# A change to a kernel

A Trainium2 kernel in Tile. Each change is traced through the code before it is run; then its result is given, and at the end why.

## The inputs

From the reference program:

~~~python
D_MODEL = 1024
BATCH = 1
SEQ = 512
DEPTH = 2
GRID_W = 64
CTX_LEN = 256
HEAD_DIM = 128
A_HEADS = 4
A_KV_HEADS = 2
B_HEADS = 4
B_KV_HEADS = 2
Q_WIDTH = (A_HEADS + B_HEADS) * HEAD_DIM
KV_WIDTH = 2 * (A_KV_HEADS + B_KV_HEADS) * HEAD_DIM
BLOCK = 128
WINDOW = 128
ROPE_THETA = 10000.0
FNET_GROUPS = 4
D_FF = 2816
CONV_W = 3
N_MOD = 6
N_ATTN_LAYERS = (DEPTH + 1) // 2
N_FOURIER_LAYERS = DEPTH // 2
EPS = 1e-6
kernel_name = "hybrid_dit_attn_fnet_convffn"
F32 = jnp.float32
_drawn_inputs = setup_inputs
def setup_inputs(seed: int = 0) -> dict:
    key = jax.random.key(seed)
    ks = jax.random.split(key, 17)
    def nrm(k, shape, scale):
        return jax.random.normal(k, shape, F32) * scale
    return {
        "x": nrm(ks[0], (BATCH, SEQ, D_MODEL), 1.0),
        "c": nrm(ks[1], (BATCH, D_MODEL), 1.0),
        "ctx": nrm(ks[2], (BATCH, CTX_LEN, D_MODEL), 1.0),
        "c_ctx": nrm(ks[3], (D_MODEL,), 1.0),
        "mod_w": nrm(ks[4], (DEPTH, D_MODEL, N_MOD * D_MODEL), 0.5 * D_MODEL ** -0.5),
        "mod_b": nrm(ks[5], (DEPTH, N_MOD * D_MODEL), 0.02),
        "norm_g": 1.0 + nrm(ks[6], (DEPTH, 4, D_MODEL), 0.02),
        "attn_w_in": nrm(ks[7], (N_ATTN_LAYERS, D_MODEL, Q_WIDTH + KV_WIDTH), D_MODEL ** -0.5),
        "attn_w_out": nrm(ks[8], (N_ATTN_LAYERS, Q_WIDTH, D_MODEL), Q_WIDTH ** -0.5),
        "q_norm_g": 1.0 + nrm(ks[9], (N_ATTN_LAYERS, HEAD_DIM), 0.02),
        "k_norm_g": 1.0 + nrm(ks[10], (N_ATTN_LAYERS, HEAD_DIM), 0.02),
        "sink": nrm(ks[11], (N_ATTN_LAYERS, B_HEADS), 0.5),
        "fourier_w_out": nrm(ks[12], (N_FOURIER_LAYERS, D_MODEL, D_MODEL), D_MODEL ** -0.5),
        "ffn_w_up": nrm(ks[13], (DEPTH, D_MODEL, 2 * D_FF), D_MODEL ** -0.5),
        "ffn_conv_w": nrm(ks[14], (DEPTH, CONV_W, 2 * D_FF), CONV_W ** -0.5),
        "ffn_conv_b": nrm(ks[15], (DEPTH, 2 * D_FF), 0.02),
        "ffn_w_down": nrm(ks[16], (DEPTH, D_FF, D_MODEL), D_FF ** -0.5),
    }
def setup_inputs(seed=0):
    import zlib
    import numpy as np
    out = dict(_drawn_inputs(seed))
    spreads = {}
    factors = {'norm_g': 3.229, 'q_norm_g': 8.0, 'k_norm_g': 8.0, 'sink': 64.0, 'ffn_conv_b': 5.395}
    for name, (base, spread) in spreads.items():
        noise = np.random.default_rng([zlib.crc32(name.encode()), seed]).standard_normal(out[name].shape)
        drawn = base * np.exp(spread * noise) if base else spread * noise
        out[name] = __import__('jax').numpy.asarray(drawn.astype(out[name].dtype))
    for name, factor in factors.items():
        out[name] = (out[name] * factor).astype(out[name].dtype)
    return out
~~~

## The kernel

This version passes the check below. Parts that the changes do not touch are left out, as marked.

~~~python
import math
from contextlib import ExitStack, contextmanager
import numpy as np
import concourse.bass as bass
import concourse.tile as tile
from concourse import mybir
from concourse._compat import with_exitstack
F32 = mybir.dt.float32
F32R = mybir.dt.float32r
BF16 = mybir.dt.bfloat16
I32 = mybir.dt.int32
AF = mybir.ActivationFunctionType
ALU = mybir.AluOpType
AX = mybir.AxisListType
PSUM = bass.MemoryType.PSUM
P = 128
D = 1024
KC = D // P
T = 512
TT = T // P
HT = T // 2
TC = 256
NK = TC + T
DFF = 2816
NF = DFF // P
HALVES = [(0, 14), (14, 8)]
NSKEW = 5
EPS = 1e-6
SCALE = P ** -0.5
NEG = -1e30
C_C, C_CC, C_MB, C_NG, C_CW, C_CB = 0, 8, 16, 112, 176, 440
C_SINK, C_QG, C_KG, C_ALL = 528, 532, 660, 788
K_ID, K_SEL, K_ALL = 0, 128, 640
@with_exitstack
def kernel_body(ctx: ExitStack, tc: tile.TileContext, a):
    nc = tc.nc
    V, S, G, PE, SY = nc.vector, nc.scalar, nc.gpsimd, nc.tensor, nc.sync
    cnt = [0]
    nbufs = {}
    def mk(pool, shape, dt=F32, tag=None, bufs=1):
        cnt[0] += 1
        n = nbufs.setdefault((id(pool), tag), (pool, bufs))[1]
        return pool.tile(shape, dt, tag=tag, name=f"{tag}_{cnt[0]}", bufs=n)
    @contextmanager
    def later(n):
        p = tc.cur_priority
        tc.cur_priority = p + n
        yield
        tc.cur_priority = p
    def f(ap):
        return ap.bitcast(F32)
    def mm3(out, ah, al, bh, bl, start, stop):
        PE.matmul(out, lhsT=ah, rhs=bh, start=start, stop=False)
        PE.matmul(out, lhsT=ah, rhs=bl, start=False, stop=False)
        PE.matmul(out, lhsT=al, rhs=bh, start=False, stop=stop)
    def split(h, l, src):
        S.copy(out=h, in_=src)
        V.tensor_tensor(out=l, in0=src, in1=f(h), op=ALU.subtract)
    cp = ctx.enter_context(tc.tile_pool(name="cp", bufs=1))
    wp = ctx.enter_context(tc.tile_pool(name="wp", bufs=1))
    def raw(shape, src):
        t = mk(wp, shape, F32, "raw", 3)
        SY.dma_start(out=t, in_=src)
        return t
    def wpair(shape):
        return mk(wp, shape, F32R, "wh", 4), mk(wp, shape, F32R, "wl", 4)
    cols = mk(cp, [P, C_ALL], F32, "cols")
    SY.dma_start(out=cols, in_=a["cols"])
    con = mk(cp, [P, K_ALL], F32, "con")
    xT = mk(cp, [P, KC, T], F32, "xT")
    yT = mk(cp, [P, KC, T], F32, "yT")
    hh = mk(cp, [P, KC, T], F32R, "hh")
    hl = mk(cp, [P, KC, T], F32R, "hl")
    ident = con[:, K_ID:K_ID + P]
    ones32 = mk(cp, [P, 32], F32, "ones32")
    V.memset(ones32, 1.0)
    mods = mk(cp, [P, 2, 6, KC], F32, "mods")
    der = mk(cp, [P, 2, 4, KC], F32, "der")
    scol = mk(cp, [P, 2, KC], F32, "scol")
    def ng(l, i):
        return cols[:, C_NG + (l * 4 + i) * KC:C_NG + (l * 4 + i + 1) * KC]
    def rsqrt(y, v, t):
        V.tensor_scalar(out=t.bitcast(I32), in0=v.bitcast(I32), scalar1=1, scalar2=None, op0=ALU.logical_shift_right)
        V.tensor_scalar(out=y.bitcast(I32), in0=t.bitcast(I32), scalar1=-1.0, scalar2=float(0x5F3759DF),
                        op0=ALU.mult, op1=ALU.add)
        for _ in range(3):
            V.tensor_tensor(out=t, in0=y, in1=y, op=ALU.mult)
            V.scalar_tensor_tensor(out=t, in0=t, scalar=-0.5, in1=v, op0=ALU.mult, op1=ALU.mult)
            V.scalar_tensor_tensor(out=y, in0=t, scalar=1.5, in1=y, op0=ALU.add, op1=ALU.mult)
    def stat_add(ps, sq, n, first, last):
        w = n // 4
        for j in range(4):
            PE.matmul(ps[32 * j:32 * j + 32, :w], lhsT=ones32, rhs=sq[:, j * w:(j + 1) * w], start=first, stop=last)
    def stat_bcast(ps, pps, n):
        w = n // 4
        v = mk(cp, [P, HT // 4], F32, "st_v", 2)[:, :w]
        t = mk(cp, [P, HT // 4], F32, "st_t", 2)[:, :w]
        r = mk(cp, [P, HT // 4], F32, "st_r", 2)[:, :w]
        V.tensor_scalar(out=v, in0=ps[:, :w], scalar1=1.0 / D, scalar2=EPS, op0=ALU.mult, op1=ALU.add)
        rsqrt(r, v, t)
        R = mk(pps, [P, T], F32, "misc", 2)
        for j in range(4):
            PE.matmul(R[:, j * w:(j + 1) * w], lhsT=con[:, K_SEL + j * P:K_SEL + (j + 1) * P], rhs=r,
                      start=True, stop=True)
        Rs = mk(cp, [P, HT], F32, "Rs", 3)
        S.copy(out=Rs[:, :n], in_=R[:, :n])
        return Rs[:, :n]
    def mod_one(h, l, src, am, bm, R):
        n = src.shape[-1]
        t = mk(cp, [P, HT], F32, "md_t", 2)[:, :n]
        V.scalar_tensor_tensor(out=t, in0=src, scalar=am, in1=R, op0=ALU.mult, op1=ALU.mult)
        S.activation(out=h, in_=t, func=AF.Identity, bias=bm, scale=1.0)
        V.scalar_tensor_tensor(out=l, in0=t, scalar=bm, in1=f(h), op0=ALU.add, op1=ALU.subtract)
    halves = [slice(0, HT), slice(HT, T)]
    class YStat:
        def __init__(self):
            self.acc = mk(cp, [P, T], F32, "acc", 1)
            self.n = [0, 0]
        def add(self, pps, src, hs):
            sl = slice(hs[0] * HT, (hs[-1] + 1) * HT)
            n = self.n[hs[0]]
# ... lines 122 to 135 left out
                stat_add(self.ps[h], sq[:, halves[h]], HT, False, True)
    def boundary(ys, h, l, gi, pps, nxt=None, out=None):
        hs = halves[h]
        R = stat_bcast(ys.ps[h], pps, HT)
        ps = mk(pps, [P, T], F32, "misc", 2) if nxt else None
        for k in range(KC):
            t = mk(cp, [P, HT], F32, "md_t", 2)
            V.scalar_tensor_tensor(out=t, in0=yT[:, k, hs], scalar=der[:, l, gi, k:k + 1], in1=R, op0=ALU.mult,
                                   op1=ALU.mult)
            (G if k % 2 else V).tensor_tensor(out=xT[:, k, hs], in0=xT[:, k, hs], in1=t, op=ALU.add)
            if nxt:
                sq = mk(cp, [P, T], F32, "sq", 2)
                S.activation(out=sq[:, :HT], in_=xT[:, k, hs], func=AF.Square)
                stat_add(ps, sq, HT, k == 0, k == KC - 1)
            elif k % 2:
                SY.dma_start(out=out[:, k - 1:k + 1, hs], in_=xT[:, k - 1:k + 1, hs])
        if nxt:
            R = stat_bcast(ps, pps, HT)
            am, bm = nxt
            for k in range(KC):
                mod_one(hh[:, k, hs], hl[:, k, hs], xT[:, k, hs], am[:, k:k + 1], bm[:, k:k + 1], R)
    def gemv_jobs(jobs, pps):
        for l, v in jobs:
            acc = mk(cp, [P, D], F32, "gacc", 1)
            for kk in range(4):
                w = raw([P, 2, D], a["mod_r"][l * 6 + v - 2, kk])
                for i in range(2):
                    k = 2 * kk + i
                    if k == 0:
                        V.tensor_scalar(out=acc, in0=w[:, i, :], scalar1=scol[:, 0, k:k + 1], scalar2=None,
                                        op0=ALU.mult)
                    else:
                        V.scalar_tensor_tensor(out=acc, in0=w[:, i, :], scalar=scol[:, 0, k:k + 1], in1=acc,
                                               op0=ALU.mult, op1=ALU.add)
                yield
            ps = mk(pps, [P, T], F32, "misc", 2)
            for j in range(4):
                PE.matmul(ps[32 * j:32 * j + 32, :256], lhsT=ones32, rhs=acc[:, j * 256:(j + 1) * 256], start=True,
                          stop=True)
            rs = mk(cp, [P, T], F32, "sq", 2)
            S.copy(out=rs[:, :256], in_=ps[:, :256])
            tp = mk(pps, [P, T], F32, "misc", 2)
            for b in range(2):
                PE.transpose(out=tp[:, b * P:(b + 1) * P], in_=rs[:, b * P:(b + 1) * P], identity=ident)
            mo = C_MB + l * 48 + v * KC
            V.tensor_tensor(out=mods[:, l, v, :].rearrange("p (j b) -> p j b", b=2),
                            in0=tp[:, :256].rearrange("p (b j r) -> p j b r", b=2, r=32)[:, :, :, 0],
                            in1=cols[:, mo:mo + KC].rearrange("p (j b) -> p j b", b=2), op=ALU.add)
            if v in (1, 4):
                V.scalar_tensor_tensor(out=der[:, l, v // 2, :], in0=mods[:, l, v, :], scalar=1.0, in1=ng(l, v // 2),
                                       op0=ALU.add, op1=ALU.mult)
            elif v in (2, 5):
                V.tensor_tensor(out=der[:, l, v // 2 + (v == 5), :], in0=mods[:, l, v, :],
                                in1=ng(l, v // 2 + (v == 5)), op=ALU.mult)
            yield
    def pump(it, n=1):
        with later(400):
            for _ in range(n):
                next(it, None)
    gem0 = None
    with ExitStack() as es:
        ap = es.enter_context(tc.tile_pool(name="ap", bufs=1, reuse_waits="tile"))
        Q = yT.rearrange("p a b -> p (a b)").rearrange("p (t d) -> p t d", d=D)
        K = mk(ap, [P, 6, T], F32, "K")
        Vv = mk(ap, [P, 6, T], F32, "V")
        qsc = mk(ap, [P, 4, TT], F32, "qsc")
        maskb = mk(ap, [P, 2, P], BF16, "maskb")
        identb = mk(ap, [P, P], BF16, "identb")
        with ExitStack() as e1:
            pj = e1.enter_context(tc.tile_pool(name="pj", bufs=1, reuse_waits="tile"))
            pps = e1.enter_context(tc.tile_pool(name="pps", bufs=1, space=PSUM, reuse_waits="tile"))
            rope = mk(pj, [P, 2, TT, P], F32, "rope")
            cT = mk(pj, [P, KC, TC], F32, "cT")
            for k in range(0, KC, 2):
                SY.dma_start(out=xT[:, k:k + 2, :], in_=a["xT"][:, k:k + 2, :])
            SY.dma_start(out=con, in_=a["con"])
            S.activation(out=scol, in_=cols[:, C_C:C_C + 16].rearrange("p (a b) -> p a b", a=2), func=AF.Silu)
            spad = mk(pj, [P, KC, 32], F32, "spad")
            V.memset(spad, 0.0)
            V.tensor_copy(out=spad[:, :, 0:2], in_=scol.rearrange("p a b -> p b a"))
            modc = mk(pj, [P, KC, 2, 2], F32, "modc")
            derc = mk(pj, [P, KC, 2], F32, "derc")
            def mod_tile(c):
                w = raw([P, KC, 256], a["mod_s"][c])
                ps = mk(pps, [P, T], F32, "misc", 2)
                for k in range(KC):
                    j = k % 4
                    PE.matmul(ps[32 * j:32 * j + 32, :256], lhsT=spad[:, k, :], rhs=w[:, k, :], start=k < 4,
                              stop=k >= 4)
                rs = mk(cp, [P, T], F32, "sq", 2)[:, :256]
                S.copy(out=rs, in_=ps[:, :256])
                tp = mk(pps, [P, T], F32, "misc", 2)
                for b in range(2):
                    PE.transpose(out=tp[:, b * P:(b + 1) * P], in_=rs[:, b * P:(b + 1) * P], identity=ident)
                md = modc[:, c, :, :]
                V.reduce_sum(out=md, in_=tp[:, :256].rearrange("p (b j r) -> p b r j", b=2, r=32)[:, :, 0:2, :],
                             axis=AX.X)
                V.tensor_tensor(out=md, in0=md, in1=cols[:, C_MB:C_MB + 16].rearrange("p (v k) -> p k v", v=2)[
                    :, c, :].unsqueeze(2).to_broadcast([P, 2, 2]), op=ALU.add)
                V.tensor_scalar(out=derc[:, c, :], in0=md[:, 1, :], scalar1=1.0, scalar2=ng(0, 0)[:, c:c + 1],
                                op0=ALU.add, op1=ALU.mult)
            def x_stats(src, n):
                ps = mk(pps, [P, T], F32, "misc", 2)
                for k in range(KC):
                    sq = mk(cp, [P, T], F32, "sq", 2)
                    S.activation(out=sq[:, :n], in_=src[:, k, :], func=AF.Square)
                    stat_add(ps, sq, n, k == 0, k == KC - 1)
                return stat_bcast(ps, pps, n)
            ch = mk(pj, [P, KC, TC], F32R, "ch")
            cl = mk(pj, [P, KC, TC], F32R, "cl")
            tiles = [(hh, hl, t, 2 + t) for t in range(TT)] + [(ch, cl, t, t) for t in range(2)]
            acc = [mk(pps, [P, T], F32, "mm", 6) for _ in tiles]
            Rx = [x_stats(xT[:, :, s], HT) for s in halves]
            rw = None
            wk_ = []
            for c in range(KC):
                mod_tile(c)
                if c == 0:
                    SY.dma_start(out=cT, in_=a["cT"])
                    Rc = x_stats(cT, TC)
                if c % 2 == 0:
                    rw = raw([P, 2, T], a["w_kva"][c // 2])
                    wh, wl = wpair([P, 2, T])
                    split(wh, wl, rw)
                for s, R in zip(halves, Rx):
                    mod_one(hh[:, c, s], hl[:, c, s], xT[:, c, s], derc[:, c, 0:1], modc[:, c, 0, 0:1], R)
                mod_one(ch[:, c, :], cl[:, c, :], cT[:, c, :], derc[:, c, 1:2], modc[:, c, 0, 1:2], Rc)
                for ps, (sh, sl, t, b) in zip(acc, tiles):
                    tk = slice(t * P, (t + 1) * P)
                    mm3(ps, sh[:, c, tk], sl[:, c, tk], wh[:, c % 2, :], wl[:, c % 2, :], c == 0, c == KC - 1)
            SY.dma_start(out=rope, in_=a["rope"])
            mask = mk(cp, [P, HT], F32, "md_t", 2).rearrange("p (a b) -> p a b", a=2)
            SY.dma_start(out=mask, in_=a["mask"])
            V.tensor_copy(out=maskb, in_=mask)
            V.tensor_copy(out=identb, in_=ident)
            def roped(dst, src, t0, gcol):
                n = src.shape[1]
                if gcol is not None:
                    g = mk(pj, [P, 2, 256], F32, "rp_g", 1)[:, :n, :]
                    V.tensor_tensor(out=g.rearrange("p t (h d) -> p (t h) d", d=P),
                                    in0=src.rearrange("p t (h d) -> p (t h) d", d=P),
                                    in1=cols[:, gcol:gcol + P].unsqueeze(1).to_broadcast([P, 2 * n, P]), op=ALU.mult)
                    src = g
                t2 = mk(pj, [P, 2, 256], F32, "rp_t", 1)[:, :n, :]
                sv = src.rearrange("p t (h s d) -> p t h s d", s=2, d=64)
                tv = t2.rearrange("p t (h s d) -> p t h s d", s=2, d=64)
                for s in range(2):
                    V.tensor_tensor(out=tv[:, :, :, s, :], in0=sv[:, :, :, 1 - s, :],
                                    in1=rope[:, 1, t0:t0 + n, s * 64:(s + 1) * 64].unsqueeze(2).to_broadcast(
                                        [P, n, 2, 64]), op=ALU.mult)
                d4 = dst.rearrange("p t (h d) -> p t h d", d=P)
                V.tensor_tensor(out=d4, in0=src.rearrange("p t (h d) -> p t h d", d=P),
                                in1=rope[:, 0, t0:t0 + n, :].unsqueeze(2).to_broadcast([P, n, 2, P]), op=ALU.mult)
                V.tensor_tensor(out=dst, in0=dst, in1=t2, op=ALU.add)
            def head_stats(ps, out):
                n = ps.shape[1] * 256
                sq = mk(cp, [P, T], F32, "sq", 2)
                S.activation(out=sq[:, :n].rearrange("p (t c) -> p t c", c=256), in_=ps, func=AF.Square)
                V.reduce_sum(out=out, in_=sq[:, :n].rearrange("p (a d) -> p a d", d=P), axis=AX.X)
# ... lines 295 to 300 left out
            def k_out(dst, src, t0, is_ctx, gcol):
                if not is_ctx:
                    roped(dst, src, t0, gcol)
                elif gcol is None:
                    S.copy(out=dst, in_=src)
                else:
                    V.tensor_tensor(out=dst.rearrange("p t (h d) -> p t h d", d=P),
                                    in0=src.rearrange("p t (h d) -> p t h d", d=P),
                                    in1=cols[:, gcol:gcol + P].unsqueeze(1).unsqueeze(1).to_broadcast(
                                        [P, src.shape[1], 2, P]), op=ALU.mult)
            for ps, (sh, sl, t, b) in zip(acc, tiles):
                S.copy(out=Vv[:, b, 0:256], in_=ps[:, 256:512])
                src = ps[:, 0:256].unsqueeze(1)
                head_stats(src, kst[:, b, :])
                k_out(K[:, b:b + 1, 0:256], src, t, sh is ch, C_KG)
            kv = kst.rearrange("p a b -> p (a b)")
            V.tensor_scalar(out=kv, in0=kv, scalar1=1.0 / P, scalar2=EPS, op0=ALU.mult, op1=ALU.add)
            rsqrt(krs, kv, ktm)
# ... lines 319 to 323 left out
            def group_weights(g):
# ... lines 325 to 330 left out
                return out
            def project(ws, sh, sl, t0):
                ps = mk(pps, [P, 2, 256], F32, "mm", 6)
                for i in range(2):
# ... lines 335 to 341 left out
            for g, kind in enumerate(["kb", "vb", "qa", "qa", "qb", "qb"]):
                ws = group_weights(g)
                for sh, sl, t0, kb in (blocks if kind[0] != "q" else blocks[:2]):
# ... lines 345 to 349 left out
                    else:
                        qi = g - 2
                        dst = Q[:, t0:t0 + 2, qi * 256:(qi + 1) * 256]
                        if kind == "qa":
                            head_stats(ps, qst[:, qi, t0:t0 + 2, :].rearrange("p a b -> p (a b)"))
                            roped(dst, ps, t0, C_QG)
                        else:
                            roped(dst, ps, t0, None)
                if g == 3:
# ... lines 359 to 364 left out
        with ExitStack() as e2:
            at = e2.enter_context(tc.tile_pool(name="at", bufs=1, reuse_waits="tile"))
            aps = e2.enter_context(tc.tile_pool(name="aps", bufs=1, space=PSUM, reuse_waits="tile"))
            class OnePs:
                def tile(self, shape, dt, tag, name, bufs):
                    return aps.tile(shape, dt, tag="tr", name=name, bufs=1)
            gem0 = gemv_jobs([(0, v) for v in (2, 3, 4, 5)], OnePs())
            def pv(head, Ps, vh, vl):
                is_a = head < 4
                po = mk(aps, [P, T], F32, "O", 1)
                for kt in range(6):
                    t = kt - 2
                    lo, hi = (0, 4) if is_a or kt < 2 else (max(0, t - 1), min(4, t + 2))
                    c0, c1 = lo * P, hi * P
                    pt = mk(aps, [P, T], F32, "PT", 2)
                    for j in range(lo, hi):
                        off = kt * P if is_a or kt < 2 else TC + (t - max(0, j - 1)) * P
                        PE.transpose(out=pt[:, j * P:(j + 1) * P], in_=Ps[j][:, off:off + P], identity=ident)
                    th = mk(at, [P, T], F32R, "th", 2)
                    tl = mk(at, [P, T], F32R, "tl", 2)
                    split(th[:, c0:c1], tl[:, c0:c1], pt[:, c0:c1])
                    mm3(po[:, c0:c1], vh[:, kt, :], vl[:, kt, :], th[:, c0:c1], tl[:, c0:c1], kt == 0, kt == 5)
                split(hh[:, head, :], hl[:, head, :], po)
            pend = None
            for kv in range(4):
                is_a = kv < 2
                c0 = kv * P
                kh, kl = wpair([P, NK])
                for b0, nb in ((0, 2), (2, 4)):
                    pt = mk(aps, [P, T], F32, "tr", 1)
                    for b in range(nb):
                        PE.transpose(out=pt[:, b * P:(b + 1) * P], in_=K[:, b0 + b, c0:c0 + P], identity=ident)
                    split(kh[:, b0 * P:(b0 + nb) * P], kl[:, b0 * P:(b0 + nb) * P], pt[:, :nb * P])
                vh, vl = wpair([P, 6, P])
                split(vh, vl, Vv[:, :, c0:c0 + P])
                for hq in range(2):
                    head = 2 * kv + hq
                    qh = mk(at, [P, T], F32R, "qh", 2)
                    ql = mk(at, [P, T], F32R, "ql", 2)
                    pt = mk(aps, [P, T], F32, "tr", 1)
                    for j in range(TT):
                        PE.transpose(out=pt[:, j * P:(j + 1) * P], in_=Q[:, j, head * P:(head + 1) * P],
                                     identity=ident)
                    split(qh, ql, pt)
                    Ps = []
                    for j in range(TT):
                        qs = slice(j * P, (j + 1) * P)
                        ps = mk(aps, [P, 1024], F32, "S", 2)
                        pr = mk(at, [P, NK], F32, "P", 6)
                        mx = mk(at, [P, 6], F32, "mx", 6)
                        if is_a:
                            for i in range(2):
# ... lines 417 to 439 left out
                        else:
                            sc = SCALE
                            sk = cols[:, C_SINK + head - 4:C_SINK + head - 3]
                            V.tensor_scalar(out=mx[:, 0:1], in0=mx[:, 0:1], scalar1=SCALE, scalar2=sk,
                                            op0=ALU.mult, op1=ALU.max)
                            V.tensor_scalar(out=mx[:, 1:2], in0=mx[:, 0:1], scalar1=-1.0, scalar2=None,
                                            op0=ALU.mult)
                        S.activation(out=pr[:, :n], in_=reg, func=AF.Exp, bias=mx[:, 1:2], scale=sc,
                                     accum_out=mx[:, 2:3])
                        if not is_a:
# ... lines 450 to 452 left out
                        G.tensor_scalar(out=pr[:, :n], in0=pr[:, :n], scalar1=mx[:, 4:5], scalar2=0.0,
                                        op0=ALU.mult, op1=ALU.add)
                        Ps.append(pr)
                    if pend is not None:
                        pv(*pend)
                    pump(gem0, 3)
                    pend = (head, Ps, vh, vl)
            pv(*pend)
            pump(gem0, 1000)
    pps = ctx.enter_context(tc.tile_pool(name="fps", bufs=1, space=PSUM, reuse_waits="tile"))
    n0 = (der[:, 0, 2, :], mods[:, 0, 3, :])
    n1 = (der[:, 1, 0, :], mods[:, 1, 0, :])
    n2 = (der[:, 1, 2, :], mods[:, 1, 3, :])
    def y_mm(pps, wts, movs, hs, start=True):
        ps = mk(pps, [P, T], F32, "mm", 6)
        sl = slice(hs[0] * HT, (hs[-1] + 1) * HT)
        n = len(wts)
        for i, ((wh, wl), (bh, bl)) in enumerate(zip(wts, movs)):
            mm3(ps[:, sl], wh, wl, bh[:, sl], bl[:, sl], i == 0, i == n - 1)
        return ps[:, sl], sl
    def out_proj(xp):
        ys = YStat()
        ws = {}
        O = [(hh[:, k, :], hl[:, k, :]) for k in range(KC)]
# ... lines 477 to 496 left out
    def ffn(l, xp, pre, mid, gem):
        ys = YStat()
        H = [(hh[:, k, :], hl[:, k, :]) for k in range(KC)]
        def up_weights(fi, i, r, extra):
# ... lines 501 to 505 left out
            return [(wh[:, k, :], wl[:, k, :]) for k in range(KC)]
        def up_mm(ps, w, sl):
            for k, ((wh, wl), (bh, bl)) in enumerate(zip(w, H)):
                mm3(ps[:, sl], wh, wl, bh[:, sl], bl[:, sl], k == 0, k == KC - 1)
# ... lines 510 to 541 left out
        for u, (fi, i, w, ps) in enumerate(first):
# ... lines 543 to 590 left out
    with ExitStack() as es:
        xp = es.enter_context(tc.tile_pool(name="xp", bufs=1, reuse_waits="tile"))
        ys = out_proj(xp)
        ys = ffn(0, xp, lambda: boundary(ys, 1, 0, 1, pps, n0), lambda y: boundary(y, 0, 0, 3, pps, n1),
                 gemv_jobs([(1, v) for v in range(6)], pps))
    with ExitStack() as es:
        up = es.enter_context(tc.tile_pool(name="up", bufs=1, reuse_waits="tile"))
        M1 = 258
        A = [mk(up, [P, 4, M1], F32R, "A%d" % i) for i in range(2)]
        B = [mk(up, [P, 4, 256], F32R, "B%d" % i) for i in range(2)]
        N = [mk(up, [4, M1], F32R, "N%d" % i) for i in range(2)]
        zs = ExitStack()
        zp = zs.enter_context(tc.tile_pool(name="zp", bufs=1, reuse_waits="tile"))
# ... lines 604 to 606 left out
        for dst, name in ((ft, "dft_c"), (ct, "dft_lc"), (st, "dft_ls")):
            r = raw(list(dst[0].shape), a[name])
            split(dst[0], dst[1], r)
        Z = [mk(zp, [P, TT, 4, M1], F32R, "Z%d" % i) for i in range(2)]
        boundary(ys, 1, 0, 3, pps, n1)
        for t in range(TT):
            ts_ = slice(t * P, (t + 1) * P)
            for g in range(4):
# ... lines 615 to 618 left out
                split(Z[0][:, t, g, :], Z[1][:, t, g, :], ps[:, :M1])
        def over_tokens(dst, sl, tab, n):
            ps = mk(pps, [P, T], F32, "mm", 6)
            m = dst[0].shape[0]
# ... lines 623 to 631 left out
        wk = es.enter_context(tc.tile_pool(name="wk", bufs=1, reuse_waits="tile"))
        ys = YStat()
# ... lines 634 to 658 left out
    with ExitStack() as es:
        xp = es.enter_context(tc.tile_pool(name="xp", bufs=1, reuse_waits="tile"))
        y1 = ys
        boundary(y1, 0, 1, 1, pps, n2)
        ys = ffn(1, xp, lambda: boundary(y1, 1, 1, 1, pps, n2),
                 lambda y: boundary(y, 0, 1, 3, pps, None, a["out"]), None)
        boundary(ys, 1, 1, 3, pps, None, a["out"])
def _constants():
    con = np.zeros((P, K_ALL), np.float32)
    con[:, K_ID:K_ID + P] = np.eye(P)
    for j in range(4):
        con[32 * j, K_SEL + j * P:K_SEL + (j + 1) * P] = 1.0
    q = np.arange(P)[:, None]
    s = np.arange(P)[None, :]
    mask = np.stack([np.where(s >= q, 0.0, NEG), np.where(s <= q, 0.0, NEG)], 1).astype(np.float32)
# ... lines 674 to 692 left out
def _layout(i):
    def colv(v):
        return np.asarray(v).reshape(-1, P).T
    perm = np.arange(P).reshape(2, 2, 32).transpose(1, 0, 2).reshape(P)
    rep = [np.broadcast_to(np.asarray(i[n]).reshape(1, -1)[:, p], (P, len(p)))
           for n, p in (("sink", np.arange(4)), ("q_norm_g", perm), ("k_norm_g", perm))]
    cols = np.concatenate([colv(i["c"]), colv(i["c_ctx"]), colv(i["mod_b"]), colv(i["norm_g"]),
                           colv(i["ffn_conv_w"]), colv(i["ffn_conv_b"])] + rep, 1)
    def chan(v):
        return v.T.reshape(KC, P, -1).transpose(1, 0, 2)
    w_in = i["attn_w_in"][0]
    hp = np.concatenate([perm, P + perm])
    def rows(cidx):
        return w_in[:, cidx].reshape(KC, P, -1)
    kva = rows(np.concatenate([1024 + hp, 1280 + np.arange(256)])).reshape(4, 2, P, T).transpose(0, 2, 1, 3)
    wi = [rows(c).transpose(1, 0, 2) for c in
          [1536 + hp, 1792 + np.arange(256), hp, 256 + hp, 512 + hp, 768 + hp]]
    mw = i["mod_w"].reshape(2, KC, P, 6, KC, P)
    mod_s = mw[0, :, :, 0:2].transpose(3, 1, 0, 2, 4).reshape(KC, P, KC, 256)
    mr = i["mod_w"].reshape(2, 4, 2, P, 6, D).transpose(0, 4, 1, 3, 2, 5).reshape(12, 4, P, 2, D)
    w_out = i["attn_w_out"][0].reshape(KC, P, 4, 256).transpose(2, 1, 0, 3)
    w_up = i["ffn_w_up"].reshape(2, KC, P, 2, NF, P).transpose(0, 4, 2, 3, 1, 5)
    wd = i["ffn_w_down"].reshape(2, NF, P, KC, P)
    out = {}
# ... lines 717 to 719 left out
    lo = wf[:, :P]
    hi = np.concatenate([np.zeros((4, 1, D), np.float32), wf[:, :P:-1]], 1)
    w_f = np.stack([lo, hi], 1).reshape(4, 2, P, KC, P).transpose(3, 2, 0, 1, 4)
    out.update(cols=cols, xT=chan(i["x"][0]), cT=chan(i["ctx"][0]), mod_s=mod_s, mod_r=mr[2:], w_kva=kva, w_in=np.stack(wi),
               w_out=w_out, w_up=w_up, w_f=w_f, w_ny=wf[:, P])
    return out
def kernel(**inputs):
    import concourse.bacc as bacc
    from concourse.bass_utils import run_bass_kernel_spmd
    nc = bacc.Bacc("TRN2", target_bir_lowering=False, num_devices=1)
    arrays = {**_layout({k: np.asarray(v) for k, v in inputs.items()}), **_constants()}
    arrays = {"in_" + k: np.ascontiguousarray(v) for k, v in arrays.items()}
    a = {}
    for n, v in arrays.items():
        a[n[3:]] = nc.dram_tensor(n, v.shape, mybir.dt.from_np(v.dtype), kind="ExternalInput").ap()
    a["out"] = nc.dram_tensor("out_xT", (P, KC, T), F32, kind="ExternalOutput").ap()
    with tile.TileContext(nc) as tc:
        kernel_body(tc, a)
    r = run_bass_kernel_spmd(nc, [arrays], core_ids=[0])
    o = r.results[0]["out_xT"]
    return np.ascontiguousarray(o.transpose(1, 0, 2).reshape(D, T).T).reshape(1, T, D)
~~~

## The check

Each version is built for the chip and then run in the instruction-level simulator with its race detector on. The run must end, and the outputs must be finite and agree with the reference within bounds. A version can fail by a data race, a semaphore race, a deadlock, NaN or inf, wrong values, a read of memory that it has not written, or a refusal by the build. The simulator fills memory that was never written with NaN and refuses most reads of bytes that still belong to an earlier tile. Tile gives a tile its slot at its first write; tiles of one tag take their slots in the order in which the code first writes them, while other ready work may be reordered; a deadlock over slots is found when the kernel is built. The race detector takes semaphore waits and drains, with what follows from them, as order. Queue order serves between TensorE's matmuls and transposes, except in the row-tile case below; on another engine it does not order a compute instruction's write after an earlier compute instruction's read, whatever the distance. It also counts as data races, when nothing orders them, two engines on one PSUM bank and 32-partition quadrant, reads included; two matmuls from different row tiles of one tiling mode into one bank and quadrant; and two Pool instructions in which different Q7 cores both read or both write the same 16 partitions, the cores being counted from each operand's start partition. A wait on an engine's compute instruction covers its earlier compute instructions. Most reads of SBUF or PSUM bytes last written under another tensor's name are refused, padding included.

## Change 1, to the kernel above

~~~diff
--- before.py
+++ after.py
@@ -30,7 +30,7 @@
 NEG = -1e30
 C_C, C_CC, C_MB, C_NG, C_CW, C_CB = 0, 8, 16, 112, 176, 440
 C_SINK, C_QG, C_KG, C_ALL = 528, 532, 660, 788
-K_ID, K_SEL, K_ALL = 0, 128, 640
+K_ID, K_SEL, K_ALL = 0, 128, 256
 @with_exitstack
 def kernel_body(ctx: ExitStack, tc: tile.TileContext, a):
     nc = tc.nc
@@ -91,20 +91,20 @@
         w = n // 4
         for j in range(4):
             PE.matmul(ps[32 * j:32 * j + 32, :w], lhsT=ones32, rhs=sq[:, j * w:(j + 1) * w], start=first, stop=last)
-    def stat_bcast(ps, pps, n):
+    def stat_bcast(ps, pps, n, pool=None, tag="misc"):
         w = n // 4
-        v = mk(cp, [P, HT // 4], F32, "st_v", 2)[:, :w]
-        t = mk(cp, [P, HT // 4], F32, "st_t", 2)[:, :w]
-        r = mk(cp, [P, HT // 4], F32, "st_r", 2)[:, :w]
+        v, t, r = (mk(pool if w > HT // 4 else cp, [P, w], F32, "st_%s%d" % (c, w), 2 - (w > HT // 4)) for c in "vtr")
         V.tensor_scalar(out=v, in0=ps[:, :w], scalar1=1.0 / D, scalar2=EPS, op0=ALU.mult, op1=ALU.add)
         rsqrt(r, v, t)
-        R = mk(pps, [P, T], F32, "misc", 2)
+        R = mk(pps, [P, T], F32, tag, 2)
         for j in range(4):
-            PE.matmul(R[:, j * w:(j + 1) * w], lhsT=con[:, K_SEL + j * P:K_SEL + (j + 1) * P], rhs=r,
-                      start=True, stop=True)
-        Rs = mk(cp, [P, HT], F32, "Rs", 3)
-        S.copy(out=Rs[:, :n], in_=R[:, :n])
-        return Rs[:, :n]
+            q = slice(32 * j, 32 * j + 32)
+            PE.matmul(R[:, j * w:(j + 1) * w], lhsT=con[q, K_SEL:K_SEL + P], rhs=r[q, :], start=True, stop=True)
+        out = []
+        for o in range(0, n, HT):
+            out.append(mk(cp, [P, HT], F32, "Rs", 3))
+            S.copy(out=out[-1], in_=R[:, o:o + HT])
+        return out
     def mod_one(h, l, src, am, bm, R):
         n = src.shape[-1]
         t = mk(cp, [P, HT], F32, "md_t", 2)[:, :n]
@@ -136,7 +136,7 @@
                 stat_add(self.ps[h], sq[:, halves[h]], HT, False, True)
     def boundary(ys, h, l, gi, pps, nxt=None, out=None):
         hs = halves[h]
-        R = stat_bcast(ys.ps[h], pps, HT)
+        R, = stat_bcast(ys.ps[h], pps, HT)
         ps = mk(pps, [P, T], F32, "misc", 2) if nxt else None
         for k in range(KC):
             t = mk(cp, [P, HT], F32, "md_t", 2)
@@ -150,15 +150,22 @@
             elif k % 2:
                 SY.dma_start(out=out[:, k - 1:k + 1, hs], in_=xT[:, k - 1:k + 1, hs])
         if nxt:
-            R = stat_bcast(ps, pps, HT)
+            R, = stat_bcast(ps, pps, HT)
             am, bm = nxt
             for k in range(KC):
                 mod_one(hh[:, k, hs], hl[:, k, hs], xT[:, k, hs], am[:, k:k + 1], bm[:, k:k + 1], R)
+    def derive(l, v):
+        if v in (1, 4):
+            V.scalar_tensor_tensor(out=der[:, l, v // 2, :], in0=mods[:, l, v, :], scalar=1.0, in1=ng(l, v // 2),
+                                   op0=ALU.add, op1=ALU.mult)
+        elif v in (2, 5):
+            n = v // 2 + (v == 5)
+            V.tensor_tensor(out=der[:, l, n, :], in0=mods[:, l, v, :], in1=ng(l, n), op=ALU.mult)
     def gemv_jobs(jobs, pps):
         for l, v in jobs:
             acc = mk(cp, [P, D], F32, "gacc", 1)
             for kk in range(4):
-                w = raw([P, 2, D], a["mod_r"][l * 6 + v - 2, kk])
+                w = raw([P, 2, D], a["mod_r"][v, kk])
                 for i in range(2):
                     k = 2 * kk + i
                     if k == 0:
@@ -181,18 +188,33 @@
             V.tensor_tensor(out=mods[:, l, v, :].rearrange("p (j b) -> p j b", b=2),
                             in0=tp[:, :256].rearrange("p (b j r) -> p j b r", b=2, r=32)[:, :, :, 0],
                             in1=cols[:, mo:mo + KC].rearrange("p (j b) -> p j b", b=2), op=ALU.add)
-            if v in (1, 4):
-                V.scalar_tensor_tensor(out=der[:, l, v // 2, :], in0=mods[:, l, v, :], scalar=1.0, in1=ng(l, v // 2),
-                                       op0=ALU.add, op1=ALU.mult)
-            elif v in (2, 5):
-                V.tensor_tensor(out=der[:, l, v // 2 + (v == 5), :], in0=mods[:, l, v, :],
-                                in1=ng(l, v // 2 + (v == 5)), op=ALU.mult)
+            derive(l, v)
+            yield
+    def gemv_pe(pps):
+        for j in range(2):
+            ps = mk(pps, [P, T], F32, "gm", 1)
+            for k in range(KC):
+                w = raw([P, 2048], a["mod_p"][j, k])
+                for q in range(4):
+                    PE.matmul(ps[32 * q:32 * q + 32, :], lhsT=spad[:, k, :], rhs=w[:, q * T:(q + 1) * T],
+                              start=k == 0, stop=k == KC - 1)
+                yield
+            rs = mk(cp, [P, T], F32, "sq", 2)
+            S.copy(out=rs, in_=ps)
+            tp = mk(pps, [P, T], F32, "gm", 1)
+            for b in range(4):
+                PE.transpose(out=tp[:, b * P:(b + 1) * P], in_=rs[:, b * P:(b + 1) * P], identity=ident)
+            V.tensor_tensor(out=mods[:, 0, 2 * j + 2:2 * j + 4, :].rearrange("p v k -> p (v k)").rearrange(
+                                "p (j b) -> p j b", b=4),
+                            in0=tp.rearrange("p (b j r) -> p j b r", b=4, r=32)[:, :, :, 0],
+                            in1=cols[:, C_MB + 16 * j + 16:C_MB + 16 * j + 32].rearrange("p (j b) -> p j b", b=4),
+                            op=ALU.add)
+            for v in (2 * j + 2, 2 * j + 3):
+                derive(0, v)
             yield
     def pump(it, n=1):
-        with later(400):
-            for _ in range(n):
-                next(it, None)
-    gem0 = None
+        for _ in range(n):
+            next(it, None)
     with ExitStack() as es:
         ap = es.enter_context(tc.tile_pool(name="ap", bufs=1, reuse_waits="tile"))
         Q = yT.rearrange("p a b -> p (a b)").rearrange("p (t d) -> p t d", d=D)
@@ -201,68 +223,116 @@
         qsc = mk(ap, [P, 4, TT], F32, "qsc")
         maskb = mk(ap, [P, 2, P], BF16, "maskb")
         identb = mk(ap, [P, P], BF16, "identb")
+        nsink = mk(ap, [P, 4], F32, "nsink")
         with ExitStack() as e1:
             pj = e1.enter_context(tc.tile_pool(name="pj", bufs=1, reuse_waits="tile"))
             pps = e1.enter_context(tc.tile_pool(name="pps", bufs=1, space=PSUM, reuse_waits="tile"))
             rope = mk(pj, [P, 2, TT, P], F32, "rope")
             cT = mk(pj, [P, KC, TC], F32, "cT")
-            for k in range(0, KC, 2):
-                SY.dma_start(out=xT[:, k:k + 2, :], in_=a["xT"][:, k:k + 2, :])
-            SY.dma_start(out=con, in_=a["con"])
+            hold = [None, None] + [v.rearrange("p a b -> p (a b)")[:, :2048].rearrange("p (k n) -> p k n", n=256)
+                                   for v in (yT[:, 0:4, :], yT[:, 4:8, :], K, Vv)] + [None, None]
+            tails = [v.rearrange("p a b -> p (a b)")[:, 2048:].rearrange("p (k n) -> p k n", n=256) for v in (K, Vv)]
+            def load_mod(c):
+                if c == KC - 1:
+                    for i in range(2):
+                        SY.dma_start(out=tails[i], in_=a["mod_s"][c, :, 4 * i:4 * i + 4, :])
+                    return
+                if hold[c] is None:
+                    hold[c] = raw([P, KC, 256], a["mod_s"][c])
+                else:
+                    SY.dma_start(out=hold[c], in_=a["mod_s"][c])
+            kva = {}
+            def load_kva(c):
+                kva[c] = raw([P, 2, T], a["w_kva"][c])
+            for o, s in enumerate(halves):
+                for k in range(0, KC, 4):
+                    SY.dma_start(out=xT[:, k:k + 4, s], in_=a["xT"][:, o, k:k + 4, :])
+                if o == 0:
+                    SY.dma_start(out=con, in_=a["con"])
+                    load_mod(0)
+            load_kva(0)
+            load_mod(1)
+            for k in range(0, KC, 4):
+                SY.dma_start(out=cT[:, k:k + 4, :], in_=a["cT"][:, k:k + 4, :])
+            for c in range(2, KC):
+                load_mod(c)
+                if c % 2 == 0:
+                    load_kva(c // 2)
             S.activation(out=scol, in_=cols[:, C_C:C_C + 16].rearrange("p (a b) -> p a b", a=2), func=AF.Silu)
-            spad = mk(pj, [P, KC, 32], F32, "spad")
+            spad = mk(ap, [P, KC, 32], F32, "spad")
             V.memset(spad, 0.0)
             V.tensor_copy(out=spad[:, :, 0:2], in_=scol.rearrange("p a b -> p b a"))
             modc = mk(pj, [P, KC, 2, 2], F32, "modc")
             derc = mk(pj, [P, KC, 2], F32, "derc")
             def mod_tile(c):
-                w = raw([P, KC, 256], a["mod_s"][c])
+                w = [tails[k // 4][:, k % 4, :] if c == KC - 1 else hold[c][:, k, :] for k in range(KC)]
                 ps = mk(pps, [P, T], F32, "misc", 2)
                 for k in range(KC):
                     j = k % 4
-                    PE.matmul(ps[32 * j:32 * j + 32, :256], lhsT=spad[:, k, :], rhs=w[:, k, :], start=k < 4,
+                    PE.matmul(ps[32 * j:32 * j + 32, :256], lhsT=spad[:, k, :], rhs=w[k], start=k < 4,
                               stop=k >= 4)
                 rs = mk(cp, [P, T], F32, "sq", 2)[:, :256]
                 S.copy(out=rs, in_=ps[:, :256])
-                tp = mk(pps, [P, T], F32, "misc", 2)
                 for b in range(2):
-                    PE.transpose(out=tp[:, b * P:(b + 1) * P], in_=rs[:, b * P:(b + 1) * P], identity=ident)
+                    PE.transpose(out=ps[:, (b + 2) * P:(b + 3) * P], in_=rs[:, b * P:(b + 1) * P], identity=ident)
                 md = modc[:, c, :, :]
-                V.reduce_sum(out=md, in_=tp[:, :256].rearrange("p (b j r) -> p b r j", b=2, r=32)[:, :, 0:2, :],
+                V.reduce_sum(out=md, in_=ps[:, 256:].rearrange("p (b j r) -> p b r j", b=2, r=32)[:, :, 0:2, :],
                              axis=AX.X)
                 V.tensor_tensor(out=md, in0=md, in1=cols[:, C_MB:C_MB + 16].rearrange("p (v k) -> p k v", v=2)[
                     :, c, :].unsqueeze(2).to_broadcast([P, 2, 2]), op=ALU.add)
                 V.tensor_scalar(out=derc[:, c, :], in0=md[:, 1, :], scalar1=1.0, scalar2=ng(0, 0)[:, c:c + 1],
                                 op0=ALU.add, op1=ALU.mult)
             def x_stats(src, n):
-                ps = mk(pps, [P, T], F32, "misc", 2)
+                ps = mk(pps, [P, T], F32, "mm", 6)
                 for k in range(KC):
-                    sq = mk(cp, [P, T], F32, "sq", 2)
-                    S.activation(out=sq[:, :n], in_=src[:, k, :], func=AF.Square)
+                    sq = mk(pj, [P, T], F32, "sqx", 2)
+                    if k % 2:
+                        V.tensor_tensor(out=sq[:, :n], in0=src[:, k, :], in1=src[:, k, :], op=ALU.mult)
+                    else:
+                        S.activation(out=sq[:, :n], in_=src[:, k, :], func=AF.Square)
                     stat_add(ps, sq, n, k == 0, k == KC - 1)
-                return stat_bcast(ps, pps, n)
+                return stat_bcast(ps, pps, n, pj, "mm")[0]
             ch = mk(pj, [P, KC, TC], F32R, "ch")
             cl = mk(pj, [P, KC, TC], F32R, "cl")
             tiles = [(hh, hl, t, 2 + t) for t in range(TT)] + [(ch, cl, t, t) for t in range(2)]
-            acc = [mk(pps, [P, T], F32, "mm", 6) for _ in tiles]
-            Rx = [x_stats(xT[:, :, s], HT) for s in halves]
-            rw = None
-            wk_ = []
-            for c in range(KC):
+            sets = [(hh, hl, xT, halves[0]), (hh, hl, xT, halves[1]), (ch, cl, cT, slice(0, TC))]
+            Rs = {}
+            kw = {}
+            acc = [None] * 6
+            def feed(c, i):
+                dh, dl, src, s = sets[i]
+                j = i // 2
+                mod_one(dh[:, c, s], dl[:, c, s], src[:, c, s], derc[:, c, j:j + 1], modc[:, c, 0, j:j + 1], Rs[i])
+                wh, wl = kw[c // 2]
+                for n in range(2 * i, 2 * i + 2):
+                    if c == 0:
+                        acc[n] = mk(pps, [P, T], F32, "mm", 6)
+                    sh, sl, t, b = tiles[n]
+                    tk = slice(t * P, (t + 1) * P)
+                    mm3(acc[n], sh[:, c, tk], sl[:, c, tk], wh[:, c % 2, :], wl[:, c % 2, :], c == 0, c == KC - 1)
+            def step(c):
                 mod_tile(c)
-                if c == 0:
-                    SY.dma_start(out=cT, in_=a["cT"])
-                    Rc = x_stats(cT, TC)
                 if c % 2 == 0:
-                    rw = raw([P, 2, T], a["w_kva"][c // 2])
-                    wh, wl = wpair([P, 2, T])
-                    split(wh, wl, rw)
-                for s, R in zip(halves, Rx):
-                    mod_one(hh[:, c, s], hl[:, c, s], xT[:, c, s], derc[:, c, 0:1], modc[:, c, 0, 0:1], R)
-                mod_one(ch[:, c, :], cl[:, c, :], cT[:, c, :], derc[:, c, 1:2], modc[:, c, 0, 1:2], Rc)
-                for ps, (sh, sl, t, b) in zip(acc, tiles):
-                    tk = slice(t * P, (t + 1) * P)
-                    mm3(ps, sh[:, c, tk], sl[:, c, tk], wh[:, c % 2, :], wl[:, c % 2, :], c == 0, c == KC - 1)
+                    kw[c // 2] = wpair([P, 2, T])
+                    split(*kw[c // 2], kva[c // 2])
+            Rs[0] = x_stats(xT[:, :, halves[0]], HT)
+            step(0)
+            feed(0, 0)
+            Rs[1] = x_stats(xT[:, :, halves[1]], HT)
+            step(1)
+            feed(1, 0)
+            feed(0, 1)
+            feed(1, 1)
+            Rs[2] = x_stats(cT, TC)
+            step(2)
+            feed(2, 0)
+            feed(2, 1)
+            for c in range(3):
+                feed(c, 2)
+            for c in range(3, KC):
+                step(c)
+                for i in range(3):
+                    feed(c, i)
             SY.dma_start(out=rope, in_=a["rope"])
             mask = mk(cp, [P, HT], F32, "md_t", 2).rearrange("p (a b) -> p a b", a=2)
             SY.dma_start(out=mask, in_=a["mask"])
@@ -271,7 +341,7 @@
             def roped(dst, src, t0, gcol):
                 n = src.shape[1]
                 if gcol is not None:
-                    g = mk(pj, [P, 2, 256], F32, "rp_g", 1)[:, :n, :]
+                    g = mk(pj, [P, 2, 256], F32, "sqx", 2)[:, :n, :]
                     V.tensor_tensor(out=g.rearrange("p t (h d) -> p (t h) d", d=P),
                                     in0=src.rearrange("p t (h d) -> p (t h) d", d=P),
                                     in1=cols[:, gcol:gcol + P].unsqueeze(1).to_broadcast([P, 2 * n, P]), op=ALU.mult)
@@ -365,10 +435,7 @@
         with ExitStack() as e2:
             at = e2.enter_context(tc.tile_pool(name="at", bufs=1, reuse_waits="tile"))
             aps = e2.enter_context(tc.tile_pool(name="aps", bufs=1, space=PSUM, reuse_waits="tile"))
-            class OnePs:
-                def tile(self, shape, dt, tag, name, bufs):
-                    return aps.tile(shape, dt, tag="tr", name=name, bufs=1)
-            gem0 = gemv_jobs([(0, v) for v in (2, 3, 4, 5)], OnePs())
+            gem0 = gemv_pe(aps)
             def pv(head, Ps, vh, vl):
                 is_a = head < 4
                 po = mk(aps, [P, T], F32, "O", 1)
@@ -383,15 +450,18 @@
                     th = mk(at, [P, T], F32R, "th", 2)
                     tl = mk(at, [P, T], F32R, "tl", 2)
                     split(th[:, c0:c1], tl[:, c0:c1], pt[:, c0:c1])
+                    yield
                     mm3(po[:, c0:c1], vh[:, kt, :], vl[:, kt, :], th[:, c0:c1], tl[:, c0:c1], kt == 0, kt == 5)
                 split(hh[:, head, :], hl[:, head, :], po)
-            pend = None
+                yield
+            V.tensor_scalar(out=nsink, in0=cols[:, C_SINK:C_SINK + 4], scalar1=-1.0, scalar2=None, op0=ALU.mult)
+            pend = iter(())
             for kv in range(4):
                 is_a = kv < 2
                 c0 = kv * P
                 kh, kl = wpair([P, NK])
                 for b0, nb in ((0, 2), (2, 4)):
-                    pt = mk(aps, [P, T], F32, "tr", 1)
+                    pt = mk(aps, [P, T], F32, "PT", 2)
                     for b in range(nb):
                         PE.transpose(out=pt[:, b * P:(b + 1) * P], in_=K[:, b0 + b, c0:c0 + P], identity=ident)
                     split(kh[:, b0 * P:(b0 + nb) * P], kl[:, b0 * P:(b0 + nb) * P], pt[:, :nb * P])
@@ -399,9 +469,9 @@
                 split(vh, vl, Vv[:, :, c0:c0 + P])
                 for hq in range(2):
                     head = 2 * kv + hq
-                    qh = mk(at, [P, T], F32R, "qh", 2)
-                    ql = mk(at, [P, T], F32R, "ql", 2)
-                    pt = mk(aps, [P, T], F32, "tr", 1)
+                    qh = mk(at, [P, T], F32R, "qh", 1)
+                    ql = mk(at, [P, T], F32R, "ql", 1)
+                    pt = mk(aps, [P, T], F32, "PT", 2)
                     for j in range(TT):
                         PE.transpose(out=pt[:, j * P:(j + 1) * P], in_=Q[:, j, head * P:(head + 1) * P],
                                      identity=ident)
@@ -410,7 +480,7 @@
                     for j in range(TT):
                         qs = slice(j * P, (j + 1) * P)
                         ps = mk(aps, [P, 1024], F32, "S", 2)
-                        pr = mk(at, [P, NK], F32, "P", 6)
+                        pr = mk(at, [P, NK], F32, "P", 8)
                         mx = mk(at, [P, 6], F32, "mx", 6)
                         if is_a:
                             for i in range(2):
@@ -440,10 +510,8 @@
                         else:
                             sc = SCALE
                             sk = cols[:, C_SINK + head - 4:C_SINK + head - 3]
-                            V.tensor_scalar(out=mx[:, 0:1], in0=mx[:, 0:1], scalar1=SCALE, scalar2=sk,
-                                            op0=ALU.mult, op1=ALU.max)
-                            V.tensor_scalar(out=mx[:, 1:2], in0=mx[:, 0:1], scalar1=-1.0, scalar2=None,
-                                            op0=ALU.mult)
+                            V.tensor_scalar(out=mx[:, 1:2], in0=mx[:, 0:1], scalar1=-SCALE,
+                                            scalar2=nsink[:, head - 4:head - 3], op0=ALU.mult, op1=ALU.min)
                         S.activation(out=pr[:, :n], in_=reg, func=AF.Exp, bias=mx[:, 1:2], scale=sc,
                                      accum_out=mx[:, 2:3])
                         if not is_a:
@@ -453,11 +521,10 @@
                         G.tensor_scalar(out=pr[:, :n], in0=pr[:, :n], scalar1=mx[:, 4:5], scalar2=0.0,
                                         op0=ALU.mult, op1=ALU.add)
                         Ps.append(pr)
-                    if pend is not None:
-                        pv(*pend)
-                    pump(gem0, 3)
-                    pend = (head, Ps, vh, vl)
-            pv(*pend)
+                        pump(pend, (1, 2, 2, 2)[j])
+                    pump(gem0, 2)
+                    pend = pv(head, Ps, vh, vl)
+            pump(pend, 10)
             pump(gem0, 1000)
     pps = ctx.enter_context(tc.tile_pool(name="fps", bufs=1, space=PSUM, reuse_waits="tile"))
     n0 = (der[:, 0, 2, :], mods[:, 0, 3, :])
@@ -666,8 +733,7 @@
 def _constants():
     con = np.zeros((P, K_ALL), np.float32)
     con[:, K_ID:K_ID + P] = np.eye(P)
-    for j in range(4):
-        con[32 * j, K_SEL + j * P:K_SEL + (j + 1) * P] = 1.0
+    con[::32, K_SEL:K_SEL + P] = 1.0
     q = np.arange(P)[:, None]
     s = np.arange(P)[None, :]
     mask = np.stack([np.where(s >= q, 0.0, NEG), np.where(s <= q, 0.0, NEG)], 1).astype(np.float32)
@@ -710,6 +776,7 @@
     mw = i["mod_w"].reshape(2, KC, P, 6, KC, P)
     mod_s = mw[0, :, :, 0:2].transpose(3, 1, 0, 2, 4).reshape(KC, P, KC, 256)
     mr = i["mod_w"].reshape(2, 4, 2, P, 6, D).transpose(0, 4, 1, 3, 2, 5).reshape(12, 4, P, 2, D)
+    mod_p = i["mod_w"][0].reshape(KC, P, 3, 2048)[:, :, 1:].transpose(2, 0, 1, 3)
     w_out = i["attn_w_out"][0].reshape(KC, P, 4, 256).transpose(2, 1, 0, 3)
     w_up = i["ffn_w_up"].reshape(2, KC, P, 2, NF, P).transpose(0, 4, 2, 3, 1, 5)
     wd = i["ffn_w_down"].reshape(2, NF, P, KC, P)
@@ -720,7 +787,7 @@
     lo = wf[:, :P]
     hi = np.concatenate([np.zeros((4, 1, D), np.float32), wf[:, :P:-1]], 1)
     w_f = np.stack([lo, hi], 1).reshape(4, 2, P, KC, P).transpose(3, 2, 0, 1, 4)
-    out.update(cols=cols, xT=chan(i["x"][0]), cT=chan(i["ctx"][0]), mod_s=mod_s, mod_r=mr[2:], w_kva=kva, w_in=np.stack(wi),
+    out.update(cols=cols, xT=chan(i["x"][0]).reshape(P, KC, 2, HT).transpose(0, 2, 1, 3), cT=chan(i["ctx"][0]), mod_s=mod_s, mod_r=mr[6:], mod_p=mod_p, w_kva=kva, w_in=np.stack(wi),
                w_out=w_out, w_up=w_up, w_f=w_f, w_ny=wf[:, P])
     return out
 def kernel(**inputs):
~~~

### Trace

1. Hunks in order.
- `K_ALL` 640 to 256; `con[::32, K_SEL:K_SEL + P] = 1.0` holds one selector block.
- `stat_bcast`: new `pool` and `tag`; four K=32 matmuls on `con[q, ...]` and `r[q, :]` into one PSUM tile `R`; returns a list of `Rs`.
- `boundary` unpacks `R,`; `derive` is factored out; `gemv_jobs` indexes `mod_r[v, kk]` with `mr[6:]`.
- `gemv_pe`: PSUM tag "gm" (1), raw tiles `[P, 2048]`, input `mod_p`; `pump` loses `later(400)`.
- Loads: `mod_s` staged in `yT`, `K`, `Vv` views and tag "raw" (3); `spad` moves to `ap`.
- `mod_tile` transposes into `ps[:, 256:]`; `x_stats` uses "mm" (6) and "sqx" (2); `feed` and `step` are interleaved.
- `roped` uses "sqx"; `pv` becomes a generator; "tr" becomes "PT"; `qh`, `ql` 1 buffer; "P" 8; `nsink` with `min`.

2. Tag "raw", three slots. First-write order: mod0, kva0, mod1, kva1 (c=2), kva2 (c=4), mod6, kva3 (c=6, after `load_mod(6)`); c=7 goes to `tails`. kva1 needs one of the first three released. mod0 is read only in `mod_tile(0)`, kva0 in the `split` of `step(0)`, mod1 in `mod_tile(1)`. All three need only `spad`, `con`, "misc", "sq" and the first `wpair`, loaded or free earlier. kva2 and mod6 take the other two slots. kva3 waits for kva1 (`step(2)`) or kva2 (`step(4)`); these splits need "wh"/"wl" slots, and four pairs fit four buffers. No cycle forms on "raw".

3. Tag "mm", six slots. `nbufs.setdefault` fixes the count at the first call, `mk(pps, [P, T], F32, "mm", 6)` in `x_stats`, so the later `tag, 2` also yields 6. Live counts: first `x_stats` takes ps and R, both released after `S.copy`. `feed(0, 0)` holds acc0 and acc1. The second `x_stats` adds two: 4. `feed(0, 1)` holds acc2 and acc3. The third `x_stats` adds two: 6, the limit. Both are released without depending on acc4 or acc5, which then take the slots. Banks: 6 + 2 "misc" = 8. This closes.

4. Tag "Rs", three slots: `Rs[0]`, `Rs[1]`, `Rs[2]` live to c=7, exactly three. With n=256, `range(0, n, HT)` gives one entry, and w=64 is not above `HT // 4`, so `v, t, r` come from `cp` with 2 buffers.

5. The new broadcast in `stat_bcast`. `R = mk(pps, [P, T], F32, tag, 2)` is 512 fp32 per partition, 2 KiB, one bank. The loop by hand, w=64:
- j=0: `lhsT=con[0:32, 128:256]`, `rhs=r[0:32, :]`, out `R[:, 0:64]`.
- j=1: partitions 32:64, out `R[:, 64:128]`.
- j=2: partitions 64:96, out `R[:, 128:192]`.
- j=3: partitions 96:128, out `R[:, 192:256]`.

Values: row 32j of `con` holds ones and the other 31 rows zeros. `stat_add` filled all 32 rows of each quadrant, so `r` is finite, and the sum is `r[32j, :]` on 128 partitions. The arithmetic is right.

Do the four writes conflict? The Trainium skill, "TensorE: Matmul & The Clock Gate", states that the row tile comes from the partition where `lhsT` and `rhs` start, at 0, 32, 64 or 96, and that matmuls in distinct row groups run concurrently. The four matmuls are thus row tiles 0, 32, 64 and 96 of one tiling mode, K=32 by M=128. Each output covers partitions 0 to 127, so all four quadrants of the same bank. In the earlier code `rhs=r` started at partition 0 with K=128, a single row tile, where queue order served.

6. Does anything order them? The columns are disjoint, so no data dependency joins j to j+1, and the loop has no other instruction between them. Tile gives two TensorE instructions queue order only. The check states that queue order does not serve across row tiles, and counts two matmuls from different row tiles of one mode into one bank and quadrant as a race. The Trainium skill, "PSUM — Partial Sum Buffer", records the same pair raising the collision error at four or more fp32 columns per matmul; here each writes 64. The pair j=0, j=1 in the first `x_stats(xT[:, :, halves[0]], HT)` is such a race, and it recurs in every `stat_bcast` call on any schedule.

7. Staging views. `yT[:, 0:4, :]` is 4×512 = 2048 elements, `[8, 256]`. `K` and `Vv` hold 3072: 2048 for mod4 and mod5, and tails of 1024 = `[4, 256]` for mod7. The DMAs write under the tiles' own names before `mod_tile` reads them. The later writes to `K`, `Vv` and `Q` follow as tracked write-after-read. `a["xT"][:, o, k:k + 4, :]` is `[P, 4, 256]`, matching `xT[:, k:k + 4, s]`.

8. `mod_tile` in one bank. The transposes read `rs`, written by `S.copy` from `ps[:, :256]`, so they follow that read. `V.reduce_sum` follows the transposes. The accumulation has ended before their start flags clear the bits. The matmuls into `ps[32 * j:32 * j + 32]` are column tiles with K=128 on separate quadrants, which is permitted.

9. `gemv_pe`. `mod_p[j, k]` covers mod columns 2048(j+1) onward, that is v = 2j+2 and 2j+3; the bias offset is `C_MB + 16 * j + 16` = `C_MB + 8v`. Quadrant q, row 0 holds columns q·512 onward; after transposing, index (j=q, b) is chunk 4q+b, matching `(v k)`. With one "gm" slot, `tp` follows the release of `ps` by `S.copy`, and `tp` needs only `rs`. Banks in `aps`: O 1, PT 2, S 4, gm 1 = 8. Yields total 18; 16 in the loop, the rest in the final pump. `mr[6:][v]` is layer 1, the only remaining use.

10. `pv` as a generator has 6+1 = 7 yields, and `(1, 2, 2, 2)` sums to 7, so each head finishes during the next. "P" holds 4+4 = 8 in traced order. "wh" holds kh and vh of two groups, 4; the next kh needs the older kh, already released. `min(-SCALE·m, -sink)` equals `-max(SCALE·m, sink)`. Lines 450 to 452, which may read `mx[:, 0:1]`, are left out and not judged.

11. SBUF, KiB per partition: `con` −1.5, "sqx" +4, "rp_g" −2, `spad` moves 1; in attention "P" +6, `qh`/`ql` −4. The net growth is small and the total cannot be formed from the printed lines.

12. Weighing. No slot cycle appears in steps 2 to 4, 9 or 10, and the values trace correctly. A refusal for space, or of the operand at partition 96, would come earlier but is not shown by any printed line; 96 is a listed tile position. The fault of steps 5 and 6 is certain on every schedule and is met in the first statistics broadcast. The forecast is a data race on the PSUM bank of `R`.

Verdict before the run: it fails with a data race (chance of passing: 5 in 100).

### Result

The version failed with a data race.

~~~text
PsumBankConflict: PSUM bank conflict (core 0): PE WRITE(mm_43_189) and the earlier PE WRITE(mm_43_189) both use PSUM bank 5, partitions 0-31, and nothing orders them: the earlier instruction is PE instruction #41 and engine PE is only synchronized with PE instructions through #32. PSUM collision: two Tensor Engine matmuls from different row tiles (stationary operands at SBUF partitions 0 and 32, tiling mode 32x128) write the same PSUM bank quadrant (partitions 0-127 and 0-127) without ordering. The PE array runs different row tiles of one tiling mode concurrently; on trn2 this is NRT error 1004 (PSUM_COLLISION) at 4 or more fp32 columns per matmul and silently wrong sums at 1-2 columns.
Prior Instruction I-190 :  PE Matmult wait:S[DVE_49]>=21 out=[dt.float32@mm_43_189_set:[[512, 128], [1, 64]]] in=[dt.float32@st_r64_42_176_set:[[64, 32], [1, 64]], dt.float32@con_2_63_set+128:[[256, 32], [1, 128]]] start_tensor_calc=True stop_tensor_calc=True tile_size=(32, 128) tile_position=(0, 0) 
Current Instruction I-191 :  PE Matmult out=[dt.float32@mm_43_189_set+64:[[512, 128], [1, 64]]] in=[dt.float32@st_r64_42_176_set+2048:[[64, 32], [1, 64]], dt.float32@con_2_63_set+8320:[[256, 32], [1, 128]]] start_tensor_calc=True stop_tensor_calc=True tile_size=(32, 128) tile_position=(32, 0) 
~~~

## Trying a fix

Steps 5 and 6 found it: I-190 and I-191, tile positions (0, 0) and (32, 0), write bank 5 through the `con[q, ...]`, `r[q, :]` matmuls. A repair needs one row tile; masking `r` to its four rows gives this and keeps `K_ALL` at 256.

~~~diff
--- before.py
+++ after.py
@@ -98,7 +98,9 @@
         rsqrt(r, v, t)
         R = mk(pps, [P, T], F32, tag, 2)
-        for j in range(4):
-            q = slice(32 * j, 32 * j + 32)
-            PE.matmul(R[:, j * w:(j + 1) * w], lhsT=con[q, K_SEL:K_SEL + P], rhs=r[q, :], start=True, stop=True)
+        rb = mk(cp, [P, HT], F32, "md_t", 2)[:, :n]
+        V.tensor_tensor(out=rb.rearrange("p (j c) -> p j c", j=4),
+                        in0=r[:, :].unsqueeze(1).to_broadcast([P, 4, w]),
+                        in1=ident.rearrange("p (j r) -> p j r", r=32)[:, :, 0:1].to_broadcast([P, 4, w]), op=ALU.mult)
+        PE.matmul(R[:, :n], lhsT=con[:, K_SEL:K_SEL + P], rhs=rb, start=True, stop=True)
         out = []
         for o in range(0, n, HT):
~~~

One K=128 matmul writes the 256 columns of `R`, so no second row tile exists. Identity columns 0, 32, 64 and 96 keep row 32j of `r` in block j, and `con` sums it onto every partition. `rb` borrows tag "md_t", whose two slots hold 1 KiB each and are released by short uses, so no space is added. What remains is a fault in left-out lines, hidden until now. Chance of passing: 77 in 100.

The patched version passed the check.

The patched version passed; it was not run on a chip. The pass confirms that no row-tile conflict is left, that the SBUF total fits and that the values agree. The patch cures the fault: one matmul on one row tile writes `R`. It gives up the four K=32 matmuls, and adds a vector multiply and a use of tag "md_t". One row tile is not the only repair, as the text before the run had it: row tiles that write separate PSUM banks, or that a wait orders, do not conflict either. Four selector blocks in `con` with K=128 would also remove the conflict, for 1.5 KiB more per partition.

## Why change 1 failed

The deciding rule is in the check and in the message: two matmuls from different row tiles of one tiling mode must not write one PSUM bank and quadrant without order, and disjoint columns do not help. Before the change `rhs=r` started at partition 0 with K=128, so all four matmuls shared one row tile and queue order served. A chip would be harmed: the Trainium skill, "PSUM — Partial Sum Buffer", reports error 1004 for such writes.

The trace in hindsight. Steps 5 and 6 decided it and hold: they named the row tiles, the shared bank and the pair j=0, j=1.

The passing run settles what was left open. Step 11 formed no total, yet the patched version fits. Steps 2 to 4, 9 and 10 found no slot cycle, and the build found none. Step 10 left the possible read of `mx[:, 0:1]` unjudged; the outputs agreed with the reference, so lines 450 to 452 did no harm there. The doubt of step 12 about the operand at partition 96 was met by the failing version, whose build did not refuse it; the patched version no longer has that operand in `stat_bcast`.

To carry over. When a change slices `lhsT` and `rhs` by partition to shrink K below 128, list each matmul's operand start partition and its output bank and quadrants. Matmuls from different row tiles of one tiling mode that write one bank and quadrant with nothing ordering them can collide even on disjoint columns, and TensorE queue order does not separate them. One row tile, a separate bank for each row tile, or a wait between them avoids it.
